# A change to a kernel

A Trainium2 kernel in Tile. Each change is traced through the code before it is run; then its result is given, and at the end why.

## The inputs

From the reference program:

~~~python
D_MODEL = 1024
BATCH = 1
SEQ = 1024
DEPTH = 2
N_A = DEPTH // 2
N_B = DEPTH - N_A
CHUNK = 64
LEFT_CHUNKS = 8
BAND = (LEFT_CHUNKS + 1) * CHUNK
PAD = LEFT_CHUNKS * CHUNK
D_RNN = D_MODEL
LRU_BLOCKS = 8
LRU_BW = D_RNN // LRU_BLOCKS
CONV_W = 4
LRU_C = 8.0
N_HEADS = 16
HEAD_DIM = D_MODEL // N_HEADS
MAX_REL = 2 * CHUNK
MIN_REL = -(CHUNK - 1)
NREL = MAX_REL - MIN_REL + 1
D_FF = 4 * D_MODEL
EPS = 1e-6
kernel_name = 'yoco_rglru_chunk_relbias_hybrid'
_drawn_inputs = setup_inputs
def setup_inputs(seed: int = 0) -> dict:
    key = jax.random.key(seed)
    ks = jax.random.split(key, 24)
    f32 = jnp.float32
    def nrm(k, shape, fan_in):
        return jax.random.normal(k, shape, f32) * (fan_in ** -0.5)
    def gain(k, shape):
        return 1.0 + 0.05 * jax.random.normal(k, shape, f32)
    x = jax.random.normal(ks[0], (BATCH, SEQ, D_MODEL), f32)
    a_norm = gain(ks[1], (N_A, D_MODEL))
    a_w_in = nrm(ks[2], (N_A, D_MODEL, 2 * D_RNN), D_MODEL)
    a_conv_w = nrm(ks[3], (N_A, CONV_W, D_RNN), CONV_W)
    a_conv_b = 0.01 * jax.random.normal(ks[4], (N_A, D_RNN), f32)
    a_w_gate = nrm(ks[5], (N_A, LRU_BLOCKS, LRU_BW, 2 * LRU_BW), LRU_BW)
    a_b_gate = 0.01 * jax.random.normal(ks[6], (N_A, LRU_BLOCKS, 2 * LRU_BW), f32)
    u = jax.random.uniform(ks[7], (N_A, D_RNN), f32, 0.9, 0.999)
    base = u ** (1.0 / LRU_C)
    a_lambda = jnp.log(base) - jnp.log1p(-base)
    a_w_out = nrm(ks[8], (N_A, D_RNN, D_MODEL), D_RNN)
    kv_norm = gain(ks[9], (D_MODEL,))
    w_kv = nrm(ks[10], (D_MODEL, 2 * N_HEADS * HEAD_DIM), D_MODEL)
    k_norm = gain(ks[11], (HEAD_DIM,))
    b_norm = gain(ks[12], (N_B, D_MODEL))
    b_w_q = nrm(ks[13], (N_B, D_MODEL, N_HEADS * HEAD_DIM), D_MODEL)
    b_q_norm = gain(ks[14], (N_B, HEAD_DIM))
    b_rel_bias = 0.1 * jax.random.normal(ks[15], (N_B, N_HEADS, NREL), f32)
    b_w_o = nrm(ks[16], (N_B, N_HEADS * HEAD_DIM, D_MODEL), N_HEADS * HEAD_DIM)
    mlp_norm = gain(ks[17], (DEPTH, D_MODEL))
    w_up = nrm(ks[18], (DEPTH, D_MODEL, D_FF), D_MODEL)
    w_down = nrm(ks[19], (DEPTH, D_FF, D_MODEL), D_FF)
    return {'x': x, 'a_norm': a_norm, 'a_w_in': a_w_in, 'a_conv_w': a_conv_w,
            'a_conv_b': a_conv_b, 'a_w_gate': a_w_gate, 'a_b_gate': a_b_gate,
            'a_lambda': a_lambda, 'a_w_out': a_w_out, 'kv_norm': kv_norm, 'w_kv': w_kv,
            'k_norm': k_norm, 'b_norm': b_norm, 'b_w_q': b_w_q, 'b_q_norm': b_q_norm,
            'b_rel_bias': b_rel_bias, 'b_w_o': b_w_o, 'mlp_norm': mlp_norm,
            'w_up': w_up, 'w_down': w_down}
def setup_inputs(seed=0):
    import zlib
    import numpy as np
    out = dict(_drawn_inputs(seed))
    spreads = {}
    factors = {'a_b_gate': 8.0,
     'kv_norm': 5.237,
     'k_norm': 8.0,
     'b_norm': 8.0,
     'b_q_norm': 8.0,
     'b_rel_bias': 8.0}
    for name, (base, spread) in spreads.items():
        noise = np.random.default_rng([zlib.crc32(name.encode()), seed]).standard_normal(out[name].shape)
        drawn = base * np.exp(spread * noise) if base else spread * noise
        out[name] = __import__('jax').numpy.asarray(drawn.astype(out[name].dtype))
    for name, factor in factors.items():
        out[name] = (out[name] * factor).astype(out[name].dtype)
    return out
~~~

## The kernel

This version passes the check below. Parts that the changes do not touch are left out, as marked.

~~~python
import heapq
import itertools
from contextlib import ExitStack
import concourse.bass as bass
import concourse.tile as tile
from concourse import mybir
from concourse._compat import with_exitstack
from concourse.masks import make_identity
F32 = mybir.dt.float32
F32R = mybir.dt.float32r
AF = mybir.ActivationFunctionType
ALU = mybir.AluOpType
P = 128
T = 1024
D = 1024
NF = 8
H2 = 512
# ... lines 18 to 21 left out
NS = 10
# ... lines 23 to 35 left out
LAT = 0.3
C_DMA = 3.8
C_ISSUE = 0.55
C_MOVE = 2.4
DEFER = 3
JP = 2
# ... lines 42 to 47 left out
V_AN, V_CW, V_CB, V_BR, V_BI, V_LAM, V_KVN, V_BN, V_MN = 0, 1, 5, 6, 7, 8, 9, 10, 11
NVEC = 13
# ... lines 50 to 55 left out
class Plan:
    def __init__(self, rate=2400):
        self.rate = rate
        self.now = self.t = self.loaded = 0.0
        self.queue, self.count, self.busy = [], 0, {}
    def use(self, engine, cost):
        self.busy[engine] = max(self.busy.get(engine, 0.0), self.t) + cost
        return self.busy[engine] + LAT
    def pe(self, columns):
        self.now = max(self.now, self.t) + columns / self.rate
        return self.now + LAT
    def load(self, words):
        self.loaded = max(self.loaded, self.t + 1.6) + words / 704
        return self.loaded + 1.1
    def start(self, chain, t=None):
        self.count += 1
        heapq.heappush(self.queue, (max(self.t, self.now) if t is None else t, self.count, chain))
    def step(self):
        self.t, _, chain = heapq.heappop(self.queue)
        y = next(chain, None)
        if isinstance(y, float):
            self.start(chain, y)
        elif y is not None:
            y.wait(chain)
    def flush(self):
        while self.queue and self.queue[0][0] <= self.now:
            self.step()
    def idle(self):
        if not self.queue:
            return False
        self.now = max(self.now, self.queue[0][0])
        return True
    def run(self, until=None):
        while self.queue and (until is None or until.at is None):
            self.step()
class Flag:
    def __init__(self, plan):
        self.plan, self.at, self.waiting = plan, None, []
    def is_set(self, t):
        return self.at is not None and self.at <= t
    def set(self, t):
        self.at = t
        for chain in self.waiting:
            self.plan.start(chain, t)
    def wait(self, chain):
        if self.at is None:
            self.waiting.append(chain)
        else:
            self.plan.start(chain, max(self.at, self.plan.t))
class Sema:
    def __init__(self, plan, n):
        self.plan, self.times, self.waiting = plan, [0.0] * n, []
# ... lines 108 to 116 left out
    def wait(self, chain):
# ... lines 118 to 121 left out
        else:
            self.waiting.append(chain)
# ... lines 124 to 140 left out
):
    nc = tc.nc
    act, dve, pool, pe = nc.scalar, nc.vector, nc.gpsimd, nc.tensor
    cp = ctx.enter_context(tc.tile_pool(name="cp", bufs=1))
    tp = ctx.enter_context(tc.tile_pool(name="tp", bufs=12))
# ... lines 146 to 149 left out
    rp = first_stage.enter_context(tc.tile_pool(name="rpa", bufs=NRAW_A))
# ... lines 151 to 153 left out
    xp = pair_stage.enter_context(tc.tile_pool(name="xp", bufs=NX, side="right"))
    ps2 = first_stage.enter_context(tc.tile_pool(name="ps2", bufs=4, space=bass.MemoryType.PSUM))
    sp = ps1 = None
# ... lines 157 to 161 left out
    def gf(s="g"):
        return gp.tile([P, H2], F32, tag="g", name=nm(s))
    def gr(s="r"):
        return gp.tile([P, H2], F32R, tag="g", name=nm(s))
    def sf(w=H2, s="s"):
        return sp.tile([P, w], F32, tag="s", name=nm(s))
# ... lines 168 to 174 left out
        return rp.tile([P, H2], F32, tag="raw", name=nm("raw"))
    def wr(s="w"):
        return wp.tile([P, H2], F32R, tag="w", name=nm(s))
    def blocks4(t):
        return t.rearrange("p (k m) -> p k m", k=4)
    def tiny():
        return tp.tile([P, 1], F32, tag="t", name=nm("t"))
    def bank(tag=None):
        if tag is None:
            tag = ("pj", "tp", "sc", "pj", "tp", "sc", "po", "sc")[ring[0] % 8]
            ring[0] += 1
        return ps1.tile([P, H2], F32, tag=tag, name=nm(tag), bufs=BANKS[tag])
    def hs(h):
        return slice(h * H2, (h + 1) * H2)
    early = [PIN]
    def dma(dst, src):
        ins = nc.sync.dma_start(dst, src)
        if early[0]:
            early[0] -= 1
            tc.keep_in_program_order(ins)
    vec = cp.tile([P, NVEC, NF], F32, name="vec")
# ... lines 196 to 218 left out
    def fetch():
        if fetched[0] == len(wlist):
            return
        src, gain, eng = wlist[fetched[0]]
        fetched[0] += 1
        raws = []
        for x in range(2):
            raw = blocks4(rawf())
            dma(raw, src[:, 4 * x : 4 * x + 4, :])
            raws.append(raw)
        loading.append((raws, gain, eng))
    def prepared():
        raws, gain, eng = loading.pop(0)
        parts = []
        for x, raw in enumerate(raws):
# ... lines 234 to 237 left out
            wh = blocks4(wr("wh"))
            act.activation(wh, raw, AF.Copy)
            yield "act", c_act(H2)
            wl = blocks4(wr("wl"))
# ... lines 242 to 246 left out
        for _ in prepared():
            pass
    def next_w(late=False):
        while len(ready) < (1 if late else 2) and fetched[0] + len(loading) > 0:
            if not loading:
                if fetched[0] == len(wlist):
                    break
                fetch()
            prep()
        while len(loading) < AHEAD and fetched[0] < len(wlist):
            fetch()
        return ready.pop(0)
# ... lines 259 to 264 left out
    def wparts(w, k):
        wh, wl = w[k // 4]
        return wh[:, k % 4, :], wl[:, k % 4, :]
    def mm(ps, wp_, xp, start, stop, more=False):
        (wh, wl), (xh, xl) = wp_, xp
        pe.matmul(ps, lhsT=wh, rhs=xh, start=start, stop=False, skip_group_check=more)
        pe.matmul(ps, lhsT=wh, rhs=xl, start=False, stop=False, skip_group_check=more)
        pe.matmul(ps, lhsT=wl, rhs=xh, start=False, stop=stop, skip_group_check=more)
    def mm3(ps, w, xs, half, span=None):
# ... lines 274 to 276 left out
    def split(src, gain=None, where=gr):
# ... lines 278 to 299 left out
        act.activation(t, r, AF.Square, scale=(0.5 / n) ** 0.5)
# ... lines 301 to 305 left out
        def add(self, half, x, eng=dve, sq=None):
# ... lines 307 to 324 left out
    plan = Plan(2260)
    R = [None, None]
    X = [[None, None] for _ in range(NF)]
# ... lines 328 to 349 left out
        act.activation(e1, e1, AF.Exp, scale=-1.0)
# ... lines 351 to 366 left out
    def a_(n):
        return 0.2 + n * 0.00086
    def d_(n):
        return 0.16 + n * 0.00106
    def p_(n):
        return 0.1 + n * 0.0024
# ... lines 373 to 393 left out
        raw = blocks4(rawf())
        dma(raw, wsrc[i][:, 4 * y : 4 * y + 4, :])
        plan.start(split_half(i, y, raw), plan.load(4 * P))
    def split_half(i, y, raw):
# ... lines 398 to 401 left out
        wh, wl = blocks4(get("wh")), blocks4(get("wl"))
# ... lines 403 to 406 left out
        last = plan.use("dve", d_(H2))
# ... lines 408 to 471 left out
        act.activation(r, ss, AF.Ln, scale=1.0 / D, bias=eps)
        yield plan.use("act", a_(H2))
        act.activation(r, r, AF.Exp, scale=-0.5)
# ... lines 475 to 477 left out
        act.activation(x, r, AF.Square, scale=(0.5 / D) ** 0.5)
        yield plan.use("act", a_(H2))
        dve.scalar_tensor_tensor(x, ss, D * EPS, x, ALU.add, ALU.mult)
        last = plan.use("dve", d_(H2))
# ... lines 482 to 484 left out
        last = plan.use("dve", d_(H2))
# ... lines 486 to 493 left out
        act.activation(hi, x, AF.Copy, scale=g)
# ... lines 495 to 498 left out
    def scale(ps):
# ... lines 500 to 505 left out
    def conv(n, ps):
# ... lines 507 to 512 left out
        act.activation(
            c, ps, AF.Identity,
            scale=vec[:, V_CW + 3, n : n + 1], bias=vec[:, V_CB, n : n + 1],
# ... lines 516 to 535 left out
        for _ in range(3):
# ... lines 537 to 543 left out
        last = plan.use("act", a_(T))
        pss.release(last)
        act.activation(t, r, AF.Tanh, scale=sp4[:, n : n + 1])
# ... lines 547 to 553 left out
        act.activation(r, r, AF.Exp, scale=sp8[:, n : n + 1])
# ... lines 555 to 558 left out
        last = plan.use("dve", 2 * d_(T))
        act.activation(t, t, AF.Sqrt, scale=0.25)
# ... lines 561 to 567 left out
        last = plan.use("pool", p_(T))
# ... lines 569 to 571 left out
        last = plan.use("dve", 2.9)
# ... lines 573 to 581 left out
        last = plan.use("act", a_(T) + TABLE)
# ... lines 583 to 586 left out
        last = plan.use("dve", d_(T))
# ... lines 588 to 595 left out
        last = plan.use("dve", 2 * d_(H2))
# ... lines 597 to 614 left out
    def tensor():
# ... lines 616 to 628 left out
        for _ in range(8):
# ... lines 630 to 633 left out
        for kind, n in order:
            if kind == "p":
# ... lines 636 to 638 left out
                pair = []
# ... lines 640 to 656 left out
        for _ in range(NG - 4 * NF - 4):
# ... lines 658 to 675 left out
        last = {}
# ... lines 677 to 697 left out
    def ahead_weights():
# ... lines 699 to 701 left out
        raw = [t[:, hs(h)] for t in (xf("raw"), xf("raw")) for h in range(2)]
# ... lines 703 to 706 left out
        pair = []
        for x in (A11, A12):
            yield goods
            yield goods
            wh, wl = gr("wh"), gr("wl")
# ... lines 712 to 723 left out
        wh, wl = gr("wh"), gr("wl")
# ... lines 725 to 733 left out
        for n, x in (("s2", A21), ("s4", A12)):
            yield goods
            yield goods
            wh, wl = gr("wh"), gr("wl")
# ... lines 738 to 742 left out
    FIRST_W = []
    A11, A12, A21, A22 = range(4)
    class Out:
        def __init__(self, resid, mg=None, keep=None):
# ... lines 747 to 752 left out
        def fetch(self, j, h):
            self.XR[j][h] = gf("xr")
            dma(self.XR[j][h], self.resid[j, :, hs(h)])
        def first(self, ps, j, h, xo=None):
            if xo is None:
                xo = xt = self.XR[j][h]
            else:
                xt = self.XR[j][h] = gf("xr")
            dve.tensor_tensor(xt, ps, xo, ALU.add)
        def last(self, j, h):
            xt = self.XR[j][h]
            if self.mg is None:
                self.norm.add(h, xt)
                self.XS[j][h] = split(xt)
                return
            dma(self.keep[j, :, hs(h)], xt)
            self.XS[j][h] = True
            if j >= NF - 2:
                return
            self.norm.add(h, xt)
            pair = j // 2
            if all(self.XS[2 * pair + b][g] for b in range(2) for g in range(2)):
                for _ in self.combine(pair):
                    pass
        def combine(self, i):
            (x11, x12), (x21, x22) = self.XR[2 * i], self.XR[2 * i + 1]
            ga, gb = (vec[:, V_MN + self.mg, j : j + 1] for j in (2 * i, 2 * i + 1))
# ... lines 780 to 783 left out
            b12, t1 = self.scratch(), self.scratch()
# ... lines 785 to 802 left out
        def pair(self):
# ... lines 804 to 808 left out
        def whole(self, Z, j0, j1=NF - 2):
            for j in range(j0, j1):
                w = next_w()
                for h in range(2):
                    self.fetch(j, h)
                for h in range(2):
                    ps = bank()
                    mm3(ps, w, Z, h)
                    self.first(ps, j, h)
                    self.last(j, h)
        def end(self, Z, ws, plan, came):
            xo = {}
            for h in range(2):
                for j in range(NF - 2, NF):
                    xo[j, h] = sf()
                    dma(xo[j, h], self.resid[j, :, hs(h)])
            for h in range(2):
                for j in range(NF - 2, NF):
                    ps = bank()
                    for k in range(NF):
                        mm3(ps, ws[j], Z, h, (k,))
                        yield plan.pe(3 * H2) - LAT
                    self.first(ps, j, h, xo[j, h])
                    came[j, h].set(plan.use("dve", d_(H2)))
                    self.last(j, h)
    class FirstOut(Out):
# ... lines 835 to 845 left out
        def pair(self):
            return gr("ah"), gr("al")
        def loads(self):
            for j in range(NF):
# ... lines 850 to 856 left out
                dma(self.xs[j], self.resid[j])
                self.came[j,].set(plan.load(T))
        def result(self, j, ps):
            yield plan.now + LAT
            yield self.came[j,]
            x = self.xs[j]
            dve.tensor_tensor(x, ps, x, ALU.add)
            last = plan.use("dve", d_(T))
            pss.release(last)
            yield last
            self.XR[j] = [x[:, hs(0)], x[:, hs(1)]]
            dma(self.keep[j], x)
            self.made[j,].set(last)
            if j % 2 and j < NF - 1:
                plan.start(self.combined(j // 2))
# ... lines 872 to 878 left out
            act.activation(q, x, AF.Square)
            last = plan.use("act", a_(T))
            self.turn[j + 1,].set(last)
            if j == 0:
                self.acc = q
                return
            yield last
            if j < NF - 3:
                dve.tensor_tensor(self.acc, self.acc, q, ALU.add)
                last = plan.use("dve", d_(T))
            else:
                for g in range(2):
                    yield goods
                    self.norm.acc[g] = gf("acc")
                    dve.tensor_tensor(self.norm.acc[g], self.acc[:, hs(g)], q[:, hs(g)], ALU.add)
                    last = plan.use("dve", d_(H2))
                bs.release(last)
            bs.release(last)
        def halved(self, n, i, src, gain=None):
            yield goods
            yield goods
            h, l = gr("h"), gr("l")
            if gain is None:
                act.activation(h, src, AF.Copy)
            else:
                act.activation(h, src, AF.Copy, scale=gain)
            yield plan.use("act", a_(H2))
            if gain is None:
                dve.tensor_tensor(l, src, h.bitcast(F32), ALU.subtract)
            else:
                dve.scalar_tensor_tensor(l, src, gain, h.bitcast(F32), ALU.mult, ALU.subtract)
            plan.use("dve", d_(H2))
            self.XT[n][i] = h, l
        def combined(self, i):
            (x11, x12), (x21, x22) = self.XR[2 * i], self.XR[2 * i + 1]
            ga, gb = (vec[:, V_MN + self.mg, j : j + 1] for j in (2 * i, 2 * i + 1))
            if i:
                yield self.first[i - 1,]
            yield from self.halved(0, i, x11, ga)
            yield from self.halved(1, i, x21, gb)
            yield bs
            b = bf("sc")
            b12, t1 = b[:, hs(0)], b[:, hs(1)]
            act.activation(b12, x12, AF.Copy, scale=ga)
            yield plan.use("act", a_(H2))
            dve.scalar_tensor_tensor(t1, x11, ga, b12, ALU.mult, ALU.subtract)
            yield plan.use("dve", d_(H2))
            yield from self.halved(4, i, t1)
            yield from self.halved(2, i, x22, gb)
            dve.scalar_tensor_tensor(t1, x22, gb, t1, ALU.mult, ALU.add)
            yield plan.use("dve", d_(H2))
            yield from self.halved(5, i, t1, -1.0)
            dve.scalar_tensor_tensor(b12, x22, gb, b12, ALU.mult, ALU.subtract)
            yield plan.use("dve", d_(H2))
            yield from self.halved(6, i, b12)
            dve.scalar_tensor_tensor(t1, x21, gb, t1, ALU.mult, ALU.subtract)
            yield plan.use("dve", d_(H2))
            yield from self.halved(3, i, t1, -1.0)
            self.first[i,].set(plan.t)
            for _ in range(3):
                bs.release(plan.busy["dve"] + LAT)
    def wload(src):
        raw = rawf()
        dma(raw, src)
        return raw
    def wsplit(raw):
        wh, wl = wr("wh"), wr("wl")
        act.activation(wh, raw, AF.Copy)
        dve.tensor_tensor(wl, raw, wh.bitcast(F32), ALU.subtract)
        return blocks4(wh), blocks4(wl)
    def up_weights(layer, q):
        raw = [wload(w_up[layer, q, x]) for x in range(4)]
        return raw, (wsplit(raw[A11]), wsplit(raw[A12])), wsplit(raw[A22])
    def up_sums(raw):
        pool.tensor_tensor(raw[A11], raw[A11], raw[A21], ALU.add)
        pool.tensor_tensor(raw[A21], raw[A21], raw[A22], ALU.add)
        s1 = wsplit(raw[A21])
        pool.tensor_tensor(raw[A22], raw[A22], raw[A11], ALU.add)
        s2 = wsplit(raw[A22])
        pool.tensor_tensor(raw[A12], raw[A12], raw[A22], ALU.add)
        return s1, s2
    def up_first(layer):
        raw = [wload(w_up[layer, 0, x]) for x in range(4)]
        a11, a12 = wsplit(raw[A11]), wsplit(raw[A12])
        pool.tensor_tensor(raw[A11], raw[A11], raw[A21], ALU.add)
        pool.tensor_tensor(raw[A21], raw[A21], raw[A22], ALU.add)
        s1 = wsplit(raw[A21])
        pool.tensor_tensor(raw[A21], raw[A22], raw[A11], ALU.add)
        pool.tensor_tensor(raw[A12], raw[A12], raw[A21], ALU.add)
        return a11, a12, s1, raw[A21], raw[A12], raw[A11], raw[A22]
    def product(o, ps, n, w, start, depth=range(4)):
        for i in depth:
            mm(
                ps, (w[0][:, i, :], w[1][:, i, :]), o.XT[n][i],
                start and i == 0, i == 3, not start and len(depth) == 4,
            )
# ... lines 975 to 981 stand in the diff
            self.part = [Flag(plan) for _ in range(7)]
            self.step = {n: Flag(plan) for n in ("t1", "t2", "z0", "z5", "v", "y", "w", "z6", "c11", "c12")}
            self.sq = [Flag(plan) for _ in range(4)]
            self.acc = [Flag(plan), Flag(plan)]
            self.low = [Flag(plan), Flag(plan)]
            self.summed = [Flag(plan), Flag(plan)]
            self.ah, self.ss, self.c = [None, None], [None, None], {}
        def x(self, j, h):
            return self.o.XR[j][h]
        def act(self, *args, **kw):
            act.activation(*args, **kw)
            return self.plan.use("act", a_(H2))
        def sub(self, out, a, b, op=ALU.subtract):
            dve.tensor_tensor(out, a, b, op)
            return self.plan.use("dve", d_(H2))
        def stt(self, *args):
            dve.scalar_tensor_tensor(*args)
            return self.plan.use("dve", d_(H2))
        def wsplit(self, name, raw, *after):
            for flag in after:
                yield flag
            wh, wl = wr("wh"), wr("wl")
            yield self.act(wh, raw, AF.Copy)
            last = self.sub(wl, raw, wh.bitcast(F32))
            self.w[name] = blocks4(wh), blocks4(wl)
            self.split[name].set(last)
        def parts(self, n, src, gain=None):
            h, l = gr("h"), gr("l")
            if gain is None:
                yield self.act(h, src, AF.Copy)
                last = self.sub(l, src, h.bitcast(F32))
            else:
                yield self.act(h, src, AF.Copy, scale=gain)
                last = self.stt(l, src, gain, h.bitcast(F32), ALU.mult, ALU.subtract)
            self.o.XT[n][3] = h, l
            self.part[n].set(last)
        def plain(self, n, j, *after):
            yield self.came[j]
            for flag in after:
                yield flag
            yield from self.parts(n, self.x(*j), self.g[j[0]])
        def mixed(self):
            ga, gb = self.g[6], self.g[7]
            yield self.came[6, 1]
            self.b12, t1 = self.o.scratch(), self.o.scratch()
            yield self.act(self.b12, self.x(6, 1), AF.Copy, scale=ga)
            yield self.stt(t1, self.x(6, 0), ga, self.b12, ALU.mult, ALU.subtract)
            yield from self.parts(4, t1)
            self.step["t1"].set(self.plan.t)
            yield self.came[7, 1]
            yield self.stt(t1, self.x(7, 1), gb, t1, ALU.mult, ALU.add)
            yield from self.parts(5, t1, -1.0)
            self.step["t2"].set(self.plan.t)
            yield self.split["s3"]
            yield self.stt(t1, self.x(7, 0), gb, t1, ALU.mult, ALU.subtract)
            yield from self.parts(3, t1, -1.0)
        def sixth(self):
            yield self.part[5]
            yield self.split["s4"]
            yield self.stt(self.b12, self.x(7, 1), self.g[7], self.b12, ALU.mult, ALU.subtract)
            yield from self.parts(6, self.b12)
        def square(self, n, j, h, *after):
            yield self.came[j, h]
# ... lines 1045 to 1047 left out
            yield self.act(q, self.x(j, h), AF.Square)
            if j == 7:
                yield self.sq[h]
            acc = self.o.norm.acc[h]
            self.sq[n].set(self.sub(acc, acc, q, ALU.add))
        def lows(self, h, *after):
# ... lines 1054 to 1056 left out
            acc = self.o.norm.acc[h]
            ah, al = self.o.pair()
            yield self.act(ah, acc, AF.Copy)
            last = self.sub(al, acc, ah.bitcast(F32))
            self.ah[h] = ah, al
            self.low[h].set(last)
        def rneg(self, h):
            yield self.summed[h]
            s = self.ss[h]
            r = gf("rneg")
            yield self.act(r, s, AF.Ln, scale=1.0 / D, bias=eps)
            yield self.act(r, r, AF.Exp, scale=-0.5)
            t = self.o.square()
            yield self.act(t, r, AF.Square, scale=(0.5 / D) ** 0.5)
# ... lines 1071 to 1073 left out
        def outer(self):
# ... lines 1075 to 1077 left out
            yield self.act(c["11"], self.z, AF.Copy)
# ... lines 1079 to 1081 left out
        def outer2(self):
# ... lines 1083 to 1085 left out
            yield self.act(c["22"], self.y, AF.Copy)
# ... lines 1087 to 1093 left out
        def product(self, ps, n, name, start, depth=range(4)):
            w = self.w[name]
            for i in depth:
                mm(
                    ps, (w[0][:, i, :], w[1][:, i, :]), self.o.XT[n][i],
                    start and i == 0, i == 3, not start,
                )
            return self.plan.pe(3 * H2 * len(depth)) - LAT
        def sums(self):
            for h in range(2):
                if self.ss[h] is None and self.low[h].is_set(self.plan.now):
                    self.ss[h] = bank("tp" if h else "po")
                    sums(self.ss[h], self.ah[h])
                    self.summed[h].set(self.plan.pe(2 * H2))
        def tensor(self, ends):
            plan, step = self.plan, self.step
            if ends is not None:
                yield from ends
            early, late = range(3), range(3, 4)
            self.y, self.z, self.v = bank("tp"), bank("pj"), bank("sc")
            for ps, n, w in ((self.z, 0, "a11"), (self.v, 1, "a12"), (self.y, 4, "s1")):
                yield self.product(ps, n, w, True, early)
            for ps, n, w, done in ((self.z, 0, "a11", "z0"), (self.v, 1, "a12", "v"), (self.y, 4, "s1", "y")):
                yield self.part[n]
                yield self.product(ps, n, w, True, late)
                step[done].set(plan.now + LAT)
            self.sums()
            for ps, n, w, done, after in (
                (self.z, 5, "s2", "z5", "c11"), (None, 2, "s4", "w", None), (self.z, 6, "s3", "z6", "c12")
            ):
                yield self.split[w]
                if after:
                    yield step[after]
                if ps is None:
                    ps = self.p = bank("tp")
                yield self.product(ps, n, w, n == 2, early)
                yield self.part[n]
                yield self.product(ps, n, w, n == 2, late)
                step[done].set(plan.now + LAT)
                self.sums()
            for h in range(2):
                if self.ss[h] is None:
# ... lines 1136 to 1142 stand in the diff
            yield last
            yield from self.wsplit("n11", self.raw[A11], self.part[6])
            yield from self.wsplit("n12", self.raw[A12])
            yield from self.wsplit("a22", self.weights[6])
        def prepare(self):
            self.g = {j: vec[:, V_MN + self.o.mg, j : j + 1] for j in (6, 7)}
            for chain in (
                self.plain(0, (6, 0)), self.plain(1, (7, 0)), self.mixed(),
                self.plain(2, (7, 1), self.part[5]), self.sixth(),
                self.square(0, 6, 0, self.part[0]), self.square(1, 6, 1, self.part[4]),
                self.square(2, 7, 0, self.part[4]), self.square(3, 7, 1, self.part[5]),
                self.lows(0), self.lows(1),
            ):
                self.plan.start(chain)
        def start(self, ends=None):
            plan = self.plan
            self.w.update(a11=self.weights[0], a12=self.weights[1], s1=self.weights[2])
            s2, s4, s3 = (self.weights[n] for n in (3, 4, 5))
            chains = [self.tensor(ends), self.outer(), self.outer2(), self.loads(), self.rneg(0), self.rneg(1)]
            for name, raw, after in (("s2", s2, 4), ("s4", s4, 5), ("s3", s3, 2)):
                if raw is None:
                    continue
                chains.append(self.wsplit(name, raw, self.part[after]))
            for chain in chains:
                plan.start(chain, plan.now)
        def result(self):
            c, w = self.c, self.w
            return (self.z, w["a22"], c["11"], c["12"], c["22"]), (self.raw, (w["n11"], w["n12"]))
    def mlp_up(o, layer, begun):
        R = []
        def relu(out, src, h, op):
            dve.scalar_tensor_tensor(out, src, 0.0, R[h], op, ALU.mult)
            act.activation(out, out, AF.Square)
        (z, a22, c11, c12, c22), ahead = begun
        tail = None
        for q in range(NQ + 1):
            if 0 < q < NQ:
                if q == 1:
                    raw, (a11, a12) = ahead
                    a22 = wsplit(raw[A22])
                else:
                    raw, (a11, a12), a22 = up_weights(layer, q)
                z, v = bank("pj"), bank("sc")
                product(o, z, 0, a11, True)
                product(o, v, 1, a12, True)
                c11 = sf()
                act.activation(c11, z, AF.Copy)
                dve.tensor_tensor(c11, v, c11, ALU.add)
            if tail is not None:
# ... lines 1192 to 1195 left out
            if q:
                s1, s2 = up_sums(raw)
                y = bank("tp")
                product(o, y, 4, s1, True)
                product(o, z, 5, s2, False)
                c12, c22 = sf(), sf()
                act.activation(c22, y, AF.Copy)
                dve.tensor_tensor(c12, z, c22, ALU.add)
                s4, s3 = wsplit(raw[A12]), wsplit(raw[A11])
                w = bank("tp")
# ... lines 1206 to 1209 left out
            else:
                R.extend((o.r(0), o.r(1)))
# ... lines 1212 to 1214 left out
            def tail(q=q, z=z, a22=a22, c11=c11, c12=c12, c22=c22):
                product(o, z, 3, a22, False)
                dma(hid[0, q], c11)
                dma(hid[2, q], c22)
                t1 = sf()
                dve.tensor_tensor(t1, c11, c12, ALU.subtract)
                dma(hid[4, q], t1)
                dve.tensor_tensor(c12, c22, c12, ALU.subtract)
                dma(hid[6, q], c12)
                t2 = sf()
                dve.scalar_tensor_tensor(t2, t1, -1.0, c22, ALU.mult, ALU.subtract)
                dma(hid[5, q], t2)
                c21 = sf()
                relu(c21, z, 0, ALU.min)
                dma(hid[1, q], c21)
                t4 = sf()
                dve.scalar_tensor_tensor(t4, t2, -1.0, c21, ALU.mult, ALU.subtract)
                dma(hid[3, q], t4)
    def mlp_down(o, layer, done, ahead=None):
        X = [[gf("x") for _ in range(2)] for _ in range(NF)]
        S = [None] * NQ
        S2 = [None] * NQ
        def block(n, q):
            def load(x):
                return wload(w_down[layer, q, x])
            if n == 0:
                a11, a21 = load(A11), gf("s3")
                dma(a21, w_down[layer, q, A21])
                w = wsplit(a11)
                dve.tensor_tensor(a21, a21, a11, ALU.add)
                S[q] = a21
            elif n == 1:
                a12, a22 = load(A12), gf("s2")
                dma(a22, w_down[layer, q, A22])
                w = wsplit(a12)
                dve.tensor_tensor(a22, a22, S[q], ALU.add)
                S2[q] = a22
            elif n == 5:
                w = wsplit(S2[q])
                a12 = load(A12)
                dve.tensor_tensor(S2[q], S2[q], a12, ALU.add)
            elif n == 4:
                a21, a22 = load(A21), load(A22)
                dve.tensor_tensor(a21, a21, a22, ALU.add)
                w = wsplit(a21)
            elif n == 6:
                w = wsplit(S[q])
            elif n == 2:
                w = wsplit(S2[q])
            else:
                w = wsplit(load(A22))
            return w
        def operand(n, q):
            t = rawf()
            dma(t, hid[n, q])
            return split(t, where=gr if n in (6, 2, 3) else wr)
        def add(banks, j0, h, op):
            for x in range(4):
                xt = X[j0 + x][h]
# ... lines 1274 to 1277 left out
        Z = [bank(tag) for tag in ("pj", "pj", "sc", "sc")]
        left = []
        for n in (0, 1, 5, 4, 6, 2, 3):
# ... lines 1281 to 1284 left out
            held = []
            for q in range(NQ):
# ... lines 1287 to 1302 left out
                held = []
# ... lines 1304 to 1320 left out
            else:
                for x in range(4):
                    xt = X[4 + x][0]
# ... lines 1324 to 1331 left out
    with tc.manual_schedule(engines=set(ENG)):
# ... lines 1333 to 1345 left out
        begin = Begin(o1, 0, FIRST_W, rawf, plan, {(j, h): o1.made[j,] for j in (6, 7) for h in range(2)})
# ... lines 1347 to 1350 left out
    rp = ctx.enter_context(tc.tile_pool(name="rp", bufs=NRAW, reuse_waits="tile"))
    wp = ctx.enter_context(tc.tile_pool(name="wp", bufs=NW, reuse_waits="tile"))
    ps1 = ctx.enter_context(tc.tile_pool(name="ps1", bufs=1, space=bass.MemoryType.PSUM, reuse_waits="tile"))
# ... lines 1354 to 1358 left out
    sp = ctx.enter_context(tc.tile_pool(name="sp", bufs=NS, reuse_waits="tile"))
# ... lines 1360 to 1362 left out
        o2.XR[j][h] = x
# ... lines 1364 to 1366 left out
    X, R = o2.XS, o2.rr
# ... lines 1368 to 1372 left out
    plan = Plan()
# ... lines 1374 to 1380 left out
    class Proj:
# ... lines 1382 to 1388 left out
        def values(self, h, ps):
# ... lines 1390 to 1400 left out
            for e in range(2):
                st = gr("vs").rearrange("p (b f) -> p b f", b=4)
                hi, lo = st[:, :, e * 64 : e * 64 + 64], st[:, :, 64 - e * 64 : 128 - e * 64]
                src = pv[:, :, e * 64 : e * 64 + 64]
# ... lines 1405 to 1481 left out
        last = None
# ... lines 1483 to 1487 left out
    def scale(h, delay):
# ... lines 1489 to 1496 left out
        act.activation(r, ss, AF.Ln, scale=1.0 / D, bias=eps)
        yield plan.use("act", c_act(H2))
        act.activation(r, r, AF.Exp, scale=-0.5)
# ... lines 1500 to 1502 left out
        last = plan.use("dve", 2 * c_dve(H2)) + c_act(H2) + LAT
# ... lines 1504 to 1507 left out
    def weight():
        if not ready:
            yield coming[0]
        w = ready.pop(0)
        if loading:
            coming.append(Flag(plan))
            plan.start(prepare())
        return w
# ... lines 1516 to 1523 left out
    class Unit:
# ... lines 1525 to 1535 left out
        def run(self):
            pr = projs[self.t]
            yield pr.made[QUERIES, self.h]
            yield pr.made[KEYS, self.h]
            yield biased[2 * self.t + self.e]
            for qi in range(2):
                plan.start(self.score(qi))
            yield self.scored[0]
            yield self.scored[1]
            for x in range(len(self.jobs)):
                yield tps
                plan.start(self.turned(x, self.transpose(x)))
                yield plan.pe(2 * P * len(self.jobs[x]))
            rows.release(plan.t)
            if self.prev is not None:
                yield self.prev.weighed
            yield pr.made[VALUES, self.h]
            if self.u == 0:
                yield pos
                room["po"] = bank("po")
            po = room["po"]
            for x in range(len(self.jobs)):
                yield self.spread[x]
                self.weigh(x, po)
                yield plan.pe(4 * P * len(self.jobs[x]) // (1 if x == len(self.jobs) - 1 else 2))
            self.weighed.set(plan.t)
            if self.u == 1:
                yield from self.leave(po)
        def score(self, qi):
# ... lines 1565 to 1570 left out
            sc = sf(640, "sc")
            mx = 3e38
            qc = slice((i % 4) * P, (i % 4 + 1) * P)
            for kh in range(2):
# ... lines 1575 to 1578 left out
                ps = bank("sc")
# ... lines 1580 to 1584 left out
                dve.tensor_tensor_reduce(
                    sc[:, a - k0 : b - k0], ps[:, kc], bias[:, 640 - k1 + a : 640 - k1 + b],
                    scale=1.0, scalar=mx, op0=ALU.add, op1=ALU.min, accum_out=m,
# ... lines 1588 to 1593 left out
            act.activation(sc[:, :wdt], sc[:, :wdt], AF.Exp, scale=-1.0, bias=mx, accum_out=sm)
# ... lines 1595 to 1597 left out
            pool.tensor_scalar(sc[:, :wdt], sc[:, :wdt], sm, 1.0, ALU.mult, ALU.mult)
            self.probs[qi] = (k0 // P, sc)
            self.scored[qi].set(plan.use("pool", c_pool(wdt)))
        def transpose(self, x):
            pt = bank("tp")
            for g, (kb, qi) in enumerate(self.jobs[x]):
                kb0, sc = self.probs[qi]
                pe.transpose(pt[:, g * P : (g + 1) * P], sc[:, (kb - kb0) * P : (kb - kb0 + 1) * P], ident)
            return pt
        def turned(self, x, pt):
# ... lines 1608 to 1610 left out
            ph, pl = gr("ph"), gr("pl")
            act.activation(ph[:, :n], pt[:, :n], AF.Copy)
# ... lines 1613 to 1631 left out
        def leave(self, po):
            t, e, h = self.t, self.e, self.h
            mine, other = SIDES[e]
            if e == 0:
                room[h] = gf("o")
            o = room[h]
            tmp = sf()
            act.activation(tmp[mine], po[other], AF.Copy)
# ... lines 1640 to 1644 left out
            if e == 1:
                yield from self.halves(t, h, room[h], dve if t >= NF - 2 else REL)
        def halves(self, k, h, o, eng):
            hi, lo = gr("h"), gr("l")
            act.activation(hi, o, AF.Copy)
            yield plan.use("act", c_act(H2))
            eng.tensor_tensor(lo, o, hi.bitcast(F32), ALU.subtract)
            last = plan.use("pool", c_pool(2 * H2)) if eng is pool else plan.use("dve", c_dve(H2))
            if k >= NF - 2:
                OS[k][h] = (hi, lo)
                split_o[k, h].set(last)
                return
            yield last
            for x, half in enumerate((hi, lo)):
                dma(od[k, x, :, hs(h)], half.bitcast(F32))
                plan.use("sp", C_ISSUE)
        def reload(self, k, h):
            OS[k][h] = gr("h"), gr("l")
            for x, half in enumerate(OS[k][h]):
                dma(half.bitcast(F32), od[k, x, :, hs(h)])
                last = plan.use("sp", C_ISSUE)
            yield last
            split_o[k, h].set(last + C_DMA)
    o3 = Out(x2d, 1, x3d)
    OS = [[None, None] for _ in range(NF)]
    split_o = {(k, h): Flag(plan) for k in range(NF) for h in range(2)}
# ... lines 1671 to 1673 left out
    biased = [Flag(plan) for _ in range(NH)]
# ... lines 1675 to 1677 left out
    def wo_steps():
        for j0 in range(0, JP, 2):
            js = range(j0, min(j0 + 2, JP))
            ws = []
            for _ in js:
                w = yield from weight()
                ws.append(w)
            late = [(j, h) for h in range(2) for j in js]
            for h in range(2):
                for j, w in zip(js, ws):
                    ps = bank("pj")
                    for k in range(NF - 1):
                        if late:
                            o3.fetch(*late.pop(0))
                            plan.use("sp", C_ISSUE)
                        if (h, j) == (0, js[-1]) and j0 == 0 and k < NF - 2:
                            plan.start(units[0].reload(k, 1))
                        yield split_o[k, h]
                        mm(ps, wparts(w, k), OS[k][h], k == 0, k == NF - 2)
                        plan.pe(3 * H2)
                        if k == NF - 2:
# ... lines 1699 to 1704 stand in the diff
            n = 0
            for y in projs[t].steps():
                if y is None:
                    n += 1
                    if t == NF - 1 and 0 <= n - 5 * NF - 2 < NF - 2:
# ... lines 1710 to 1715 stand in the diff
    due = [START]
    for c in cost:
        due.append(due[-1] + (total - START) * c / sum(cost))
    filled = begun = 0
    blocked = None
    with tc.manual_schedule(engines=set(ENG)) if ENG else ExitStack():
        plan.start(load_bias(0))
        for h in range(2):
            plan.start(scale(h, SC[h]))
        while True:
            plan.flush()
            if begun < len(units) and filled >= due[begun] and rows.free(plan.now):
                n = units[begun]
                begun += 1
                rows.take()
                if (n.h, n.u) == (0, 0) and 2 * n.t + n.e + 1 < NH:
                    plan.start(load_bias(2 * n.t + n.e + 1))
                plan.start(n.run())
                continue
            if fill is not None and (begun == len(units) or filled < due[begun] + SLACK):
                if blocked is None or blocked.is_set(plan.now):
                    blocked = next(fill, True)
                    if blocked is None:
                        filled += 1
                    elif blocked is True:
                        fill = blocked = None
# ... lines 1742 to 1765 stand in the diff
        dma(outT[j, :, hs(h)], x)
    mlp_up(o3, 1, begun)
    mlp_down(o3, 1, done2)
_NAMES = [
    "xT", "w_in", "w_gate", "w_out", "w_kv", "w_q", "w_o", "w_up", "w_down", "vecs", "hnorm", "relb",
]
def _layout(inp):
    import numpy as np
    f = {k: np.asarray(v) for k, v in inp.items()}
    def blocks(w):
        nb = w.shape[1] // P
        return w.reshape(NF, P, nb, P).transpose(2, 1, 0, 3)
    a = {}
    a["xT"] = f["x"][0].T.reshape(NF, P, T)
    a["w_in"] = blocks(f["a_w_in"][0])
    a["w_gate"] = f["a_w_gate"][0].transpose(1, 0, 2)
    a["w_out"] = blocks(f["a_w_out"][0])
    a["w_kv"] = blocks(f["w_kv"])
    a["w_q"] = blocks(f["b_w_q"][0])
    a["w_o"] = blocks(f["b_w_o"][0])
    up = f["w_up"].reshape(2, 4, 2, P, 16, 2, P).transpose(0, 4, 5, 2, 3, 1, 6)
    a["w_up"] = up.reshape(2, 16, 4, P, 4 * P)
# ... lines 1788 to 1797 left out
def kernel(**inputs):
    import numpy as np
    import concourse.bacc as bacc
    from concourse.bass_utils import run_bass_kernel_spmd
# ... lines 1802 to 1804 left out
    for name in _NAMES:
        a = lay[name]
        arrays[f"in_{name}"] = a
        args.append(
            nc.dram_tensor(f"in_{name}", a.shape, mybir.dt.from_np(a.dtype), kind="ExternalInput").ap()
        )
    args.append(nc.dram_tensor("out_0", (NF, P, T), F32, kind="ExternalOutput").ap())
# ... lines 1812 to 1816 left out
~~~

## The check

Each version is built for the chip and then run in the instruction-level simulator with its race detector on. The run must end, and the outputs must be finite and agree with the reference within bounds. A version can fail by a data race, a semaphore race, a deadlock, NaN or inf, wrong values, a read of memory that it has not written, or a refusal by the build. The simulator fills memory that was never written with NaN and refuses most reads of bytes that still belong to an earlier tile. Tile gives a tile its slot at its first write; tiles of one tag take their slots in the order in which the code first writes them, while other ready work may be reordered; a deadlock over slots is found when the kernel is built. The race detector takes semaphore waits and drains, with what follows from them, as order. Queue order serves between TensorE's matmuls and transposes, except in the row-tile case below; on another engine it does not order a compute instruction's write after an earlier compute instruction's read, whatever the distance. It also counts as data races, when nothing orders them, two engines on one PSUM bank and 32-partition quadrant, reads included; two matmuls from different row tiles of one tiling mode into one bank and quadrant; and two Pool instructions in which different Q7 cores both read or both write the same 16 partitions, the cores being counted from each operand's start partition. A wait on an engine's compute instruction covers its earlier compute instructions. Most reads of SBUF or PSUM bytes last written under another tensor's name are refused, padding included.

## Change 1, to the kernel above

~~~diff
--- before.py
+++ after.py
@@ -975,7 +975,7 @@
     class Begin:
         def __init__(self, o, layer, weights, get, plan, came):
             self.o, self.layer, self.get, self.plan, self.came = o, layer, get, plan, came
-            self.weights = weights
+            self.weights, self.go = weights, None
             self.w = {}
             names = ("s2", "s4", "s3", "a22", "n11", "n12")
             self.split = {n: Flag(plan) for n in names}
@@ -1136,7 +1136,7 @@
                     yield self.low[h]
                     self.sums()
         def loads(self):
-            yield self.plan.t
+            yield self.plan.t if self.go is None else self.go
             self.raw = [wload(w_up[self.layer, 1, x]) for x in range(4)]
             for x in range(4):
                 last = self.plan.load(H2)
@@ -1699,6 +1699,128 @@
                             o3.first(ps, j, h)
                             plan.use("dve", c_dve(H2))
                         yield None
+    def result(j, h, ps):
+        yield plan.now + LAT
+        xt = o3.XR[j][h]
+        dve.tensor_tensor(xt, ps, xt, ALU.add)
+        yield plan.use("dve", d_(H2))
+        dma(o3.keep[j, :, hs(h)], xt)
+        o3.XS[j][h] = True
+        pair = j // 2
+        if all(o3.XS[2 * pair + b][g] for b in range(2) for g in range(2)):
+            plan.start(combined(pair))
+        acc = o3.norm.acc[h]
+        if acc is None:
+            o3.norm.acc[h] = q = gf("acc")
+        else:
+            q = sf()
+        act.activation(q, xt, AF.Square)
+        yield plan.use("act", a_(H2))
+        if acc is not None:
+            dve.tensor_tensor(acc, acc, q, ALU.add)
+            plan.use("dve", d_(H2))
+    def halved(n, i, src, gain=None):
+        h, l = gr("h"), gr("l")
+        if gain is None:
+            act.activation(h, src, AF.Copy)
+        else:
+            act.activation(h, src, AF.Copy, scale=gain)
+        yield plan.use("act", a_(H2))
+        if gain is None:
+            dve.tensor_tensor(l, src, h.bitcast(F32), ALU.subtract)
+        else:
+            dve.scalar_tensor_tensor(l, src, gain, h.bitcast(F32), ALU.mult, ALU.subtract)
+        yield plan.use("dve", d_(H2)) - LAT
+        o3.XT[n][i] = h, l
+    def combined(i):
+        (x11, x12), (x21, x22) = o3.XR[2 * i], o3.XR[2 * i + 1]
+        ga, gb = (vec[:, V_MN + o3.mg, j : j + 1] for j in (2 * i, 2 * i + 1))
+        yield from halved(0, i, x11, ga)
+        yield from halved(1, i, x21, gb)
+        b12, t1 = sf(), sf()
+        act.activation(b12, x12, AF.Copy, scale=ga)
+        yield plan.use("act", a_(H2))
+        dve.scalar_tensor_tensor(t1, x11, ga, b12, ALU.mult, ALU.subtract)
+        yield plan.use("dve", d_(H2))
+        yield from halved(4, i, t1)
+        yield from halved(2, i, x22, gb)
+        dve.scalar_tensor_tensor(t1, x22, gb, t1, ALU.mult, ALU.add)
+        yield plan.use("dve", d_(H2))
+        yield from halved(5, i, t1, -1.0)
+        dve.scalar_tensor_tensor(b12, x22, gb, b12, ALU.mult, ALU.subtract)
+        yield plan.use("dve", d_(H2))
+        yield from halved(6, i, b12)
+        dve.scalar_tensor_tensor(t1, x21, gb, t1, ALU.mult, ALU.subtract)
+        yield plan.use("dve", d_(H2))
+        yield from halved(3, i, t1, -1.0)
+        joined[i].set(plan.t)
+    def held_steps():
+        held[7] = yield from weight()
+        held[JP] = yield from weight()
+        for h in range(2):
+            o3.fetch(JP, h)
+            held[JP, h] = bank("pj")
+            for k in range(NF - 1):
+                mm(held[JP, h], wparts(held[JP], k), OS[k][h], k == 0, False)
+                plan.pe(3 * H2)
+                yield None
+    def rest():
+        for h in range(2):
+            yield split_o[NF - 1, h]
+            mm(held[JP, h], wparts(held[JP], NF - 1), OS[NF - 1][h], False, True)
+            yield plan.pe(3 * H2) - LAT
+            plan.start(result(JP, h, held[JP, h]))
+            for j in range(JP):
+                ps = bank("tp" if j else "sc")
+                mm(ps, wparts(held[7], j), OS[NF - 1][h], True, True)
+                yield plan.pe(3 * H2) - LAT
+                plan.start(result(j, h, ps))
+        for j in range(JP + 1, NF - 2):
+            w = yield from weight()
+            for h in range(2):
+                o3.fetch(j, h)
+            if j == JP + 1:
+                done.set(plan.t)
+            for h in range(2):
+                ps = bank("pj")
+                for k in range(NF):
+                    mm(ps, wparts(w, k), OS[k][h], k == 0, k == NF - 1)
+                    yield plan.pe(3 * H2) - LAT
+                plan.start(result(j, h, ps))
+        ended.set(plan.t)
+    def up_chain():
+        yield done
+        raw = [wload(w_up[1, 0, x]) for x in range(4)]
+        for _ in range(4):
+            last = plan.use("sp", C_ISSUE)
+        yield last + C_DMA
+        def wsplit(raw):
+            wh, wl = wr("wh"), wr("wl")
+            act.activation(wh, raw, AF.Copy)
+            yield plan.use("act", a_(H2))
+            dve.tensor_tensor(wl, raw, wh.bitcast(F32), ALU.subtract)
+            yield plan.use("dve", d_(H2))
+            pieces.append((blocks4(wh), blocks4(wl)))
+        pieces = []
+        yield from wsplit(raw[A11])
+        pool.tensor_tensor(raw[A11], raw[A11], raw[A21], ALU.add)
+        yield from wsplit(raw[A12])
+        pool.tensor_tensor(raw[A21], raw[A21], raw[A22], ALU.add)
+        yield plan.use("pool", 2 * p_(H2))
+        yield from wsplit(raw[A21])
+        pool.tensor_tensor(raw[A21], raw[A22], raw[A11], ALU.add)
+        pool.tensor_tensor(raw[A12], raw[A12], raw[A21], ALU.add)
+        weights.extend((*pieces, raw[A21], raw[A12], raw[A11], raw[A22]))
+        upped.set(plan.use("pool", 2 * p_(H2)))
+    def ends():
+        yield ended
+        ws = {}
+        for j in range(NF - 2, NF):
+            ws[j] = yield from weight()
+        begin.go.set(plan.t)
+        yield from o3.end(OS, ws, plan, came)
+        yield joined[-1]
+    held, weights = {}, []
     def filling():
         for t in range(NF):
             projs.append(Proj(t))
@@ -1710,6 +1832,8 @@
                         plan.start(units[0].reload(n - 5 * NF - 2, 0))
                 yield y
         yield from wo_steps()
+        yield from held_steps()
+    ended = Flag(plan)
     fill = filling()
     total = 8 * 6 * NF + 2 * JP * (NF - 1)
     cost = [1.0 if n.h else FR for n in units]
@@ -1742,24 +1866,18 @@
                     continue
             if not plan.idle():
                 break
-    wl7 = next_w()
-    for j in range(JP):
-        for h in range(2):
-            ps = bank()
-            mm(ps, wparts(wl7, j), OS[NF - 1][h], True, True)
-            xt = o3.XR[j][h]
-            dve.tensor_tensor(xt, ps, xt, ALU.add)
-            o3.last(j, h)
-    o3.whole(OS, JP, JP + 1)
-    weights = up_first(1)
-    o3.whole(OS, JP + 1)
-    ws = {j: next_w() for j in range(NF - 2, NF)}
     with tc.manual_schedule(engines=set(ENG)):
-        plan = Plan(2260)
+        done, upped = Flag(plan), Flag(plan)
         came = {(j, h): Flag(plan) for j in range(NF - 2, NF) for h in range(2)}
+        joined = [Flag(plan) for _ in range(NF // 2 - 1)]
+        plan.rate = 2260
+        plan.start(rest())
+        plan.start(up_chain())
+        plan.run(upped)
         begin = Begin(o3, 1, weights, sf, plan, came)
+        begin.go = Flag(plan)
         begin.prepare()
-        begin.start(o3.end(OS, ws, plan, came))
+        begin.start(ends())
         plan.run()
         begun = begin.result()
     def done2(j, h, x):
~~~

### Trace

1. The diff, hunk by hunk.
 - `Begin.__init__`: a new field `go = None`.
 - `Begin.loads`: yields `self.go` instead of a time when `go` is set. It guards four `wload` tiles (tag raw).
 - Large hunk: generators `result`, `halved`, `combined`, `held_steps`, `rest`, `up_chain`, `ends`. Tags: g (xr, acc, h, l), s (q, b12, t1), raw, w. Banks: pj, tp, sc, plus the ring through `end`. DRAM written: `o3.keep`.
 - `filling`: appends `held_steps()`, then creates `ended`.
 - Tail: the sequential `next_w`/`whole`/`up_first` block goes. One manual schedule continues the old `plan` with rate 2260 and starts `rest`, `up_chain` and `Begin`.

2. Names and generator protocol. `yield self.plan.t if self.go is None else self.go` parses as one conditional, so the first `Begin` (go None) keeps its old behaviour. Flags go through `y.wait(chain)` and floats through `self.start(chain, y)`. In `filling`, `weight()` may yield a Flag, and the loop tests `blocked.is_set(plan.now)`. `done`, `came`, `joined`, `upped` and `begin` are closure names first needed once `rest` and `up_chain` run. `done`, `upped`, `came` and `joined` are bound before `plan.start(rest())`. Of the new generators, `begin` is used only in `ends`, which starts after `begin.go = Flag(plan)`. No name is unbound.

3. Weight order. Old: JP=2 columns in `wo_steps`, then `wl7`, then columns 2, 3, 4, 5, 6, 7. New: `held[7]`, `held[2]`, then j=3, 4, 5 in `rest`, then 6, 7 in `ends`. The sequence is the same. `ends` starts only after `ended`, so the two consumers of `ready` never interleave.

4. Held accumulation. `mm(held[JP, h], wparts(held[JP], k), OS[k][h], k == 0, False)` runs k=0..6: start at k=0, no stop. `rest` adds k=7 with `False, True`. Each half has its own bank, so could another start in that bank clear its bits? The ring lists pj twice in eight, and later code takes pj twice at once for Z. The two held tiles are different live tiles, and the next `bank("pj")` comes at j=3. `OS[0..6]` are already made: `wo_steps` yields `split_o[k, h]` for all k below 7 and both h. `rest` yields `split_o[7, h]` before the k=7 read.

5. Could the j=3 pj bank wait for a reader traced behind it? First trip, h=0: three matmuls, then `plan.start(result(2,0,...))`. `result` yields only LAT=0.3. Each following product costs 3*512/2260 = 0.68, so the DVE add is traced before the second product ends. For h=1, two products follow `result(2,1)` before j=3. Middle trip, j=4: each pj tile has eight products (5.4) after its start. Last, j=5: the same. The slot wait falls on an add already traced, and that add needs only earlier PE work.

6. The tp and sc banks in `rest`: column 0 takes sc, column 1 tp. Each is read by a `result` traced during the next products. The Tile dependencies order the PE write against the DVE read, so the PSUM collision the Trainium skill's PSUM page warns of is covered. `end` takes four ring banks, and `self.first` is traced before any reuse.

7. Values. `wo_steps` left xr + sum k≤6 in `XR[0..1]`. `result` adds the k=7 product. For j=2..5 the XR tile holds the residual and the bank the full sum. Squares: the first `result` (j=2) makes `acc` by ACT straight into a g tile, and each later one squares into `sf()` and adds. The test of `acc` and the assignment occur in one step without a yield, so no second call sees None. All of columns 0..5 enter once; `Begin.square` adds 6 and 7 with the same unscaled Square.

8. `combined` against the printed `FirstOut.combined`: factors 0 x11, 1 x21, 4 t1, 2 x22, 5 minus t1, 6 b12, 3 minus t1, with the same intermediate formulas. t1 is rewritten after `halved(4, i, t1)` has traced both reads, so the write after read is seen by the tile history. `XT[n][i]` is set for i=0..2; `Begin.parts` sets index 3.

9. Is XT ready when `Begin.tensor` uses depth 0..2? `ends` yields only `joined[-1]`. Chain 0 starts after column 1, chain 1 after column 3, chain 2 after column 5. Each has the same fifteen-odd stages on the same engine clocks, and `end` adds 32 products (about 22) first. The earlier chains are well finished.

10. `up_chain` against `up_first`: split A11, A11+=A21, split A12, A21+=A22, split A21, A21=A22+A11, A12+=A21. The list is pieces (a11, a12, s1), then A21, A12, A11, A22: seven entries, matching indices 0..6 in `Begin.start` and `weights[6]`. The splits read A11 before Pool overwrites it, in trace order. `plan.run(upped)` ends after `extend`, so `begin.start` finds all entries. Pool operands are SBUF only.

11. Slots, g tag. Does the interleaving raise the peak? A pair's four xr tiles give way to fourteen XT tiles; OS holds 32 to `end`. The highest point is then likely in `end`, with XT, OS, acc and the new xr sharing the tag, as in the old order. `held_steps` brings two xr tiles forward while units still run. NG is left out, so this total cannot be formed.

12. Slots, w tag. `held[7]` and `held[2]` hold eight tiles until `OS[7]` exists, which needs ACT work of the last units. Meanwhile `weight()` has started one more preparation, whose ACT writes would sit in front of that work if no slot is free: a possible cycle. `wo_steps` already keeps two weights across waits on `split_o` with one more preparing, which is the same count of weights. NW is not printed; nothing printed makes the cycle occur.

13. Slots, s tag, NS=10. Near the start of `end`: four xo, b12 and t1 of chain 2, perhaps those of chain 1, one or two q. That is at most ten. A further wait falls on tiles whose readers are traced soon from independent work.

14. Slots, raw tag. The four up tiles are loaded at j=3, where `up_first` loaded them. `go` holds the next four until both last weights are taken, which keeps the old order.

15. Weighing. No race, unwritten read or value fault was found. The riskiest new access is the pair of held weights and pj banks kept open across the last units. The `split_o[7, h]` yield, with `result` traced 0.3 later, closes the bank side; the slot count of w stays partly unseen. The forecast is a pass, with a slot deadlock as the main alternative.

Verdict before the run: it passes the check (chance of passing: 73 in 100).

### Result

The version passed the check.

## Why change 1 passed

A near version deadlocked:

~~~text
DeadlockException: Deadlock detected!
Tile raw_3712_15110 (needed by I-15111, InstDMACopy from kernel.py::191) is waiting for a slot of tag 'raw' of pool 'rp' (bufs=8); all of that tag's slots are held by raw_3662_14915, raw_3663_14917, raw_3664_14919, raw_3665_14921, raw_3703_15074, raw_3709_15104, raw_3710_15106, raw_3711_15108.
Tile pj_3755_15273 (needed by I-15274, InstMatmult from kernel.py::270) is waiting for a slot of tag 'pj' of pool 'ps1' (bufs=2); all of that tag's slots are held by pj_3720_15146, pj_3734_15200.
If the tiles on a line above must be live at the same time, raise bufs= for their tag or give some of them another tag.
[cut]
~~~

From that version to this one:

~~~diff
--- before.py
+++ after.py
@@ -976,5 +976,5 @@
         def __init__(self, o, layer, weights, get, plan, came):
             self.o, self.layer, self.get, self.plan, self.came = o, layer, get, plan, came
-            self.weights = weights
+            self.weights, self.go = weights, None
             self.w = {}
             names = ("s2", "s4", "s3", "a22", "n11", "n12")
@@ -1137,5 +1137,5 @@
                     self.sums()
         def loads(self):
-            yield self.plan.t
+            yield self.plan.t if self.go is None else self.go
             self.raw = [wload(w_up[self.layer, 1, x]) for x in range(4)]
             for x in range(4):
@@ -1818,4 +1818,5 @@
         for j in range(NF - 2, NF):
             ws[j] = yield from weight()
+        begin.go.set(plan.t)
         yield from o3.end(OS, ws, plan, came)
         yield joined[-1]
@@ -1875,4 +1876,5 @@
         plan.run(upped)
         begin = Begin(o3, 1, weights, sf, plan, came)
+        begin.go = Flag(plan)
         begin.prepare()
         begin.start(ends())
~~~

Raw slots were the easiest place to break. `rp` has `bufs=8`. `up_chain` loads four raw tiles, and all four stay held until `Begin` splits s2, s4, s3 and a22. The first three wait for `part` flags that need columns 6 and 7 from `end`. `loads` takes four more; its `n11` waits for `part[6]`, and a22 is split behind it. Four plus four is eight, so a late weight's raw tile does not fit beside them: while it holds a slot, the fourth load has none.

`begin.go.set(plan.t)` stands after both late `weight()` calls, and `yield self.plan.t if self.go is None else self.go` holds the four loads until then. Before the change, `ws = {j: next_w() ...}` ahead of `begin.start` gave that order.

The near version lacks only this. There `loads` started with `begin.start`, while `rest` still needed weights. The holders fit: raw_3662 to raw_3665 are likely `up_chain`'s, raw_3703 a weight half, and raw_3709 to raw_3711 the first three of `loads`, whose fourth, raw_3712, waits. All loads go through `nc.sync.dma_start`, so later weight and residual loads likely stand behind it. That would stop the adds freeing pj_3720 and pj_3734, so pj_3755 waits too. What keeps raw_3703 held is not in the lines shown. The rule, first writes in code order over eight slots, comes from the check and the message.

On a chip. No chip run of this version is shown, and a pass in the simulator leaves that open.

The trace in hindsight. The forecast was right. Step 14 decided it: it names `go` and the restored order, but works out neither the eight slots nor the cycle behind them, and step 15 ranks the held banks as riskier. Step 5 is false in "that add needs only earlier PE work": `result` also reads `o3.XR[j][h]`, loaded by `o3.fetch`, so it needs a DMA on the sync queue too. Step 9 is false in "fifteen-odd stages": seven `halved` calls of two yields plus five others make 19. Steps 11 and 12 rested on the left-out NG and NW, and step 9 on estimated times. The pass settles the doubts over the g, w and s slots, and XT being set in time, for the build.

To carry over. When a scheduled chain loads tiles ahead into a tag shared with a consumer still fetching, count the tag's slots at that moment and find the flag that holds the early loads until the last fetch its own release depends on.
